# A change to a kernel

A Trainium2 kernel in raw Bass. Each change is traced through the code before it is run; then its result is given, and at the end why.

## The inputs

From the reference program:

~~~python
D_MODEL = 2048
BATCH = 1
SEQ = 256
DEPTH = 1
N_Q_HEADS = 16
N_KV_HEADS = 4
Q_GROUP = N_Q_HEADS // N_KV_HEADS
HEAD_DIM = 128
WINDOW = 128
BLOCK = 128
ATTN_WIDTH = N_Q_HEADS * HEAD_DIM
KV_WIDTH = N_KV_HEADS * HEAD_DIM
SSM_WIDTH = D_MODEL // 2
SSM_GROUP = 16
SSM_GROUPS = SSM_WIDTH // SSM_GROUP
SSM_STATE = 64
DT_MIN = 1e-3
DT_MAX = 1e-1
PEER_HEADS = 8
N_KEYS = 128
N_EXPERTS = N_KEYS * N_KEYS
PEER_QDIM = 256
PEER_HALF = PEER_QDIM // 2
PEER_TOPK = 16
PEER_TOKEN_BLOCK = 128
RMS_EPS = 1e-6
IN_WIDTH = ATTN_WIDTH + 2 * KV_WIDTH + SSM_WIDTH + 2 * D_MODEL
IN_SPLITS = (ATTN_WIDTH, ATTN_WIDTH + KV_WIDTH, ATTN_WIDTH + 2 * KV_WIDTH,
             ATTN_WIDTH + 2 * KV_WIDTH + SSM_WIDTH,
             ATTN_WIDTH + 2 * KV_WIDTH + SSM_WIDTH + D_MODEL)
MIX_WIDTH = D_MODEL
ATTN_WIDTH_2 = MIX_WIDTH // 2
REC_WIDTH = MIX_WIDTH - ATTN_WIDTH_2
N_ATTN_HEADS = 8
V_HEAD_DIM = ATTN_WIDTH_2 // N_ATTN_HEADS
QK_NOPE_DIM = 128
QK_ROPE_DIM = 64
Q_BLOCK = 128
def setup_inputs(seed=0):
    out = dict(first_inputs(seed))
    for name, value in second_inputs(seed + 1).items():
        if name != "x":
            out[name + "_2"] = value
    return out
def setup_inputs(seed=0):
    import zlib
    import numpy as np
    out = dict(_drawn_inputs(seed))
    spreads = {}
    factors = {'mix_norm_g': 3.569,
     'q_norm_g': 6.414,
     'k_norm_g': 6.442,
     'attn_sink': 3.943,
     'ssm_a_re': 64.0,
     'q_norm_g_2': 2.703,
     'k_head_norm_g_2': 2.68,
     'b_rgate_2': 6.192,
     'b_igate_2': 2.901,
     'ffn_norm_g_2': 7.547,
     'ssm_b_re': 2.902,
     'ssm_b_im': 2.893,
     'ssm_c_re': 2.805,
     'ssm_c_im': 2.923,
     'ffn_norm_g': 4.398,
     'conv_b_2': 3.257,
     'attn_out_norm_g_2': 2.903,
     'rec_out_norm_g_2': 2.909}
    for name, (base, spread) in spreads.items():
        noise = np.random.default_rng([zlib.crc32(name.encode()), seed]).standard_normal(out[name].shape)
        drawn = base * np.exp(spread * noise) if base else spread * noise
        out[name] = __import__('jax').numpy.asarray(drawn.astype(out[name].dtype))
    for name, factor in factors.items():
        out[name] = (out[name] * factor).astype(out[name].dtype)
    return out
~~~

## The kernel

This version passes the check below. Parts that the changes do not touch are left out, as marked.

~~~python
from contextlib import ExitStack
import numpy as np
import concourse.bass as bass
from concourse import mybir
F32 = mybir.dt.float32
I32 = mybir.dt.int32
U32 = mybir.dt.uint32
ALU = mybir.AluOpType
ACT = mybir.ActivationFunctionType
AX = mybir.AxisListType.X
ds = bass.ds
P = 128
T = 256
NT = T // P
D = 2048
KD = D // P
SLOTS = 8
SLOT = 2048
KS = 4
EPS = 1e-6
ROUND = 12582912.0
TWO_PI_BELOW = float(np.nextafter(np.float32(2 * np.pi), np.float32(0)))
HUGE = 1e30
NQ, NKV, HD, WINDOW = 16, 4, 128, 128
GQ = NQ // NKV
SSM_W = 1024
SSM_K = SSM_W // P
PAIRS = 4
NKEY, TOPK, PH = 128, 16, 8
UNITS = NT * PH
TOK_G = P // TOPK
GRP = P // TOK_G
RING = 8
GATHERS = 2 * UNITS * TOPK
DENSE = 32
SKIP = 32768
Q_LORA, KV_LORA, ROPE, NH2 = 512, 256, 64, 8
NOPE = 128
QKD = NOPE + ROPE
W_C = Q_LORA + KV_LORA + ROPE
REC = 1024
CONV = 4
LRU_C = 8.0
ROPE_THETA = 10000.0
PI_A, PI_B = 6.28125, 0.0019340515136718750
PI_C = float(2 * np.pi - PI_A - PI_B)
R_U, R_QKV, R_GATE, R_GLU, R_AO, R_WO, R_PQ = 0, 1, 4, 8, 10, 12, 14
R_IN2, R_MID, R_WO2, R_PQ2 = 16, 19, 20, 22
B_U, B_QKV, B_GLU, B_AO, B_WO, B_PQ = 0, 1, 8, 12, 14, 16
B_IN2, B_UQ, B_WO2, B_PQ2 = 20, 23, 27, 31
BC = 128
CHUNKS = 2 * PH
QUERY_SLOTS = (0, 1, 2, 3, 6, 7)
MORE_USES = (1, 1, 1, 1, -2, -2, 0, 0)
def uses(b, r):
    return r + MORE_USES[b] if isinstance(r, int) and r >= R_IN2 else r
def query_slot(i, r_pq):
    b = QUERY_SLOTS[i % 6]
    return b, uses(b, r_pq) + i // 6
class Steps:
    def __init__(self, eng, sem):
        self.eng, self.sem, self.n = eng, sem, 0
    def add(self, ins):
        ins.then_inc(self.sem, 1)
        self.n += 1
        return self.n
    def wait(self, upto=None):
        upto = self.n if upto is None else upto
        if upto:
            self.eng.wait_ge(self.sem, upto)
    def link(self, ins):
        self.add(ins)
        self.wait()
    def clear(self):
        self.wait()
        self.eng.sem_clear(self.sem)
        self.n = 0
def down_place(u, k):
    return TOPK + (u - 1) * 2 * TOPK + 2 * k + 1 if u else k
def up_place(u, g):
# ... lines 81 to 89 stand in the diff
FIRST_UP = 169
def gate_batch_at(n):
    return GATE_AT.get(n)
def up_part_at(n):
    return min(max(n - FIRST_UP, 0) * 3 // 2, 4 * DENSE)
def two_blocks(nc, a, out):
    ctx = ExitStack()
    with ctx:
        def sb(name, cols, dt=F32):
            return ctx.enter_context(nc.sbuf_tensor(name, [P, cols], dt))
        def sem(name):
            return ctx.enter_context(nc.semaphore(name))
        wring = sb("wring", SLOTS * SLOT)
        big = sb("big", SLOTS * SLOT)
        xs = sb("xs", NT * D)
        hs = sb("hs", NT * D)
        ht = sb("ht", KD * T)
        sc = sb("sc", 7168)
        cn = sb("cn", 912)
        wslot = wring[:, :].rearrange("p (s c) -> p s c", s=SLOTS)
        gslot = big[:, :].rearrange("p (s c) -> p s c", s=SLOTS)
        x = xs[:, :].rearrange("p (t c) -> p t c", t=NT)
        h = hs[:, :].rearrange("p (t c) -> p t c", t=NT)
        hT = ht[:, :].rearrange("p (k n) -> p k n", k=KD)
        uT = hs[:, 0:2048].rearrange("p (k n) -> p k n", k=SSM_K)
        yT = hs[:, 2048:4096].rearrange("p (k n) -> p k n", k=SSM_K)
        proj = big[:, 0:14336].rearrange("p (t c) -> p t c", t=NT)
        C_K, C_V, C_GA, C_GB = 2048, 2560, 3072, 5120
        ident = cn[:, 0:128]
        iota_t = cn[:, 128:384]
        mask_b = cn[:, 384:386]
        mask_c = cn[:, 416:544]
        quarter = cn[:, 544:546]
        nslope = cn[:, 546:562]
        sink = cn[:, 562:578]
        nsink = cn[:, 578:594]
        ssm_d = cn[:, 594:602]
        stat = cn[:, 602:634]
        iota16 = cn[:, 128:144]
        ones_c = cn[:, 636:637]
        par = cn[:, 640:752]
        tok_mod = cn[:, 752:760]
        tok_div = cn[:, 760:776]
        col_mask = cn[:, 776:904].rearrange("p (r c) -> p r c", r=4)
        row_a = cn[:, 904:912]
        psum = [ctx.enter_context(nc.psum_tensor(f"bank{i}", [P, 512], F32)) for i in range(8)]
        dense_bank = psum[0:4]
        tb = psum[4:6]
        mb = psum[6:8]
        x_loaded = sem("x_loaded")
        small_loaded = sem("small_loaded")
        wfull = [sem(f"wfull{b}") for b in range(SLOTS)]
        wused = [sem(f"wused{b}") for b in range(SLOTS)]
        pair_evac = [sem(f"pair_evac{g}") for g in range(2)]
        consts_ready = sem("consts_ready")
        gain_loaded = sem("gain_loaded")
        msq_ready = sem("msq_ready")
        rms_ready = sem("rms_ready")
        h_ready = sem("h_ready")
        tb_filled = sem("tb_filled")
        tb_evac = sem("tb_evac")
        dve = sem("dve_steps")
        acs = sem("act_steps")
        pls = sem("pool_steps")
        ssm_loaded = sem("ssm_loaded")
        sp_in = sem("ssm_param_dve")
        sp_act = sem("ssm_param_act")
        sp_t = sem("ssm_param_transposed")
        sp_done = sem("ssm_param_done")
        bc_loaded = sem("bc_loaded")
        ct_done = sem("ct_transposed")
        ct_evac = sem("ct_evacuated")
        bpad_ready = sem("bpad_ready")
        bt_done = sem("bt_transposed")
        bt_evac = sem("bt_evacuated")
        bu_done = sem("bu_done")
        bu_used = sem("bu_used")
        f_ready = sem("phase_ready")
        p_raw = sem("phase_in_turns_ready")
        e_ready = sem("rotation_ready")
# ... lines 170 to 203 left out
        spread_ready = sem("indices_spread")
        turned = sem("indices_turned")
# ... lines 206 to 211 left out
        v_done = sem("weights_turned")
        stat_ready = sem("weight_blocks_ready")
# ... lines 214 to 269 left out
        def cut(base, sizes):
            at, res = base, []
# ... lines 272 to 325 left out
        w_blocks = sub(rBL).rearrange("p (b g c) -> p b g c", b=2, g=GRP)
# ... lines 327 to 389 left out
        def _(sp):
# ... lines 391 to 422 left out
            def dense_experts(layer, r_pq, down_t, up_t):
# ... lines 424 to 432 left out
                for m in range(DENSE):
# ... lines 434 to 438 left out
                    for j in range(4):
                        c, r = divmod(4 * m + j, DENSE)
# ... lines 441 to 472 left out
        def _(pool):
# ... lines 474 to 479 left out
            st.add(pool.affine_select(out=ident, in_=ident, compare_op=ALU.not_equal, fill=1.0, base=0,
                                      pattern=[[-1, P]], channel_multiplier=1))
            st.link(pool.iota(iota_t, pattern=[[1, T]], base=0, channel_multiplier=0,
# ... lines 483 to 503 left out
            st.link(pool.iota(dist, pattern=[[P, NT], [-1, T]], base=0, channel_multiplier=1,
# ... lines 505 to 507 left out
            for sign in (1, -1):
                st.link(pool.affine_select(out=dist, in_=dist, compare_op=ALU.is_ge, fill=HUGE, base=WINDOW,
                                           pattern=[[-sign * P, NT], [sign, T]], channel_multiplier=-sign))
            pool.sem_inc(dist_ready, 1)
            def slot_free(layer, m):
                if m == 6:
                    pool.wait_ge(keys_evac, 4 * (layer + 1))
                elif m == 7:
# ... lines 516 to 519 left out
                if m < TOPK:
                    pool.wait_ge(dots_done, layer * UNITS * TOPK + m + 1)
                elif m >= GATHERS - TOPK:
                    pool.wait_ge(up_used, layer * UNITS * GRP + m - (GATHERS - TOPK) + (UNITS - 1) * GRP + 1)
                elif (m - TOPK) % 2 == 0:
                    pool.wait_ge(up_used, layer * UNITS * GRP + (m - TOPK) // 2 + 1)
                else:
                    pool.wait_ge(dots_done, layer * UNITS * TOPK + TOPK + (m - TOPK) // 2 + 1)
# ... lines 528 to 533 left out
            def popularity_constants(layer):
# ... lines 535 to 537 left out
                st.link(pool.iota(chan, pattern=[[0, 1]], base=0, channel_multiplier=1,
                                  allow_small_or_imprecise_dtypes=True))
                st.link(pool.affine_select(out=below, in_=below, compare_op=ALU.is_gt, fill=0.0, base=0,
                                           pattern=[[-1, P]], channel_multiplier=1))
                pool.sem_inc(pop_const, 1)
            def gathers(layer, down, up):
                base = layer * UNITS
                for u in range(UNITS + 1):
                    for k in range(TOPK):
                        if u:
                            if k == 0:
                                pool.wait_ge(stage_t_ready, base + u)
                            i = (u - 1) * GRP + k
                            fetch(layer, up_place(u - 1, k), up, u_idx[:, i:i + 1])
                        if u < UNITS:
                            if k == 0:
                                pool.wait_ge(stage_ready, base + u + 1)
                            i = u * TOPK + k
# ... lines 556 to 566 left out
            for lo in (0, 2 * P):
                st.link(pool.affine_select(out=causal[:, lo:lo + P], in_=causal[:, lo:lo + P], compare_op=ALU.is_ge,
                                           fill=-HUGE, base=0, pattern=[[-1, P]], channel_multiplier=1))
# ... lines 570 to 573 left out
        def _(pe):
            def dense_slot(b, r, lhs, used, kt=KD, w_cols=512):
                g, per = b // 4, kt // KS
                if b % per == 0 and used is not None:
# ... lines 578 to 587 left out
            def dense_slot_T(b, r, rhs, used):
                g = b // 4
                if b % 4 == 0 and used is not None:
# ... lines 591 to 648 left out
            def ssm_tile(k):
                at = (0, 3, 5, 6, 7)
                slots = [divmod(7 * k + i, SLOTS) for i in range(7)]
# ... lines 652 to 777 left out
            def turn_early(n):
                pe.wait_ge(spread_ready, n + 1)
                pe.matmul(tb[0][:, 256:256 + GRP], sub(rCA)[:, 0:P], tok_div, start=True, stop=True).then_inc(turned, 1)
            def query_chunk(layer, r_pq, b_pq, i):
# ... lines 782 to 784 left out
                for part in range(4):
# ... lines 786 to 794 left out
                    elif part == 0:
                        key_scores(layer, b_pq, i - 1)
                    elif (i, part) == (6, 1):
# ... lines 798 to 800 left out
                    elif (i, part) == (8, 2):
                        sum_squares(layer, 1)
                    elif (i, part) == (9, 1):
                        turn_sums(layer)
                    elif (i, part) == (9, 3):
                        list_product(layer)
                    elif i in (11, 13) and part == 2:
                        turn_early(layer * UNITS + i // 2 - 5)
# ... lines 809 to 815 left out
            def down_quarter(layer, i):
                r, part = divmod(i, 4)
# ... lines 818 to 827 left out
            def up_part(layer, i):
                c, r = divmod(i, DENSE)
                m = i // 4
                if i == 0:
                    pe.wait_ge(dd_evac, (layer + 1) * (DENSE // 2))
                    pe.wait_ge(gate_evac, (layer + 1) * GRP)
# ... lines 834 to 842 left out
            def turn_indices(n):
                pe.wait_ge(spread_ready, n + 1)
                pe.matmul(turn_bank[:, 0:GRP], sub(rCA)[:, 0:P], tok_div, start=True, stop=True).then_inc(turned, 1)
            def turn_weights(n):
                pe.wait_ge(wrep_ready, n + 1)
                pe.matmul(turn_bank[:, GRP:2 * GRP], sub(rWR), tok_div, start=True, stop=True).then_inc(v_done, 1)
            def turn_selections(layer, t):
                pe.wait_ge(stage_t_ready, layer * UNITS + (t + 1) * PH)
                if t:
                    pe.wait_ge(gate_evac, layer * GRP + GRP // 2)
# ... lines 853 to 869 left out
            def turn_gates(layer, b):
                n = layer * GRP + b
# ... lines 872 to 877 left out
            def row_sums(layer, u, g):
                m, j = up_place(u, g), g // 4
                if g == 0:
                    pe.wait_ge(stat_ready, layer * UNITS + u + 1)
# ... lines 882 to 889 left out
            def expert_products(layer):
                base = layer * UNITS
                pe.wait_ge(stage_t_ready, base + 2)
                for i in range(quarter_at(0)):
                    down_quarter(layer, i)
                for u in range(UNITS + 1):
                    for g in range(GRP):
                        n = u * GRP + g
                        if u and g == 0:
                            turn_weights(base + u - 1)
                        if gate_batch_at(n - 1) is not None and gate_batch_at(n - 1) % 2:
                            turn_gates(layer, gate_batch_at(n - 1) // 2)
                        if gate_batch_at(n) is not None:
                            dense_gates(layer, gate_batch_at(n))
                        if turned_at(n) is not None:
                            turn_indices(base + turned_at(n))
# ... lines 906 to 1016 left out
        def _(act):
# ... lines 1018 to 1080 left out
            def ssm_tile(k):
                done_after = {0: 1, 1: 3, 2: 3, 3: 5, 4: 5, 5: 7, 6: 7}
                ends = [divmod(7 * k + i, SLOTS) + (done_after[i],) for i in range(7) if (7 * k + i) % 4 == 3]
# ... lines 1084 to 1086 left out
                for s in range(8):
# ... lines 1088 to 1090 left out
                    if k * 8 + s + 1 < 8 * SSM_K:
                        raw_phase(*divmod(k * 8 + s + 1, 8))
# ... lines 1093 to 1129 left out
                    nmax = nmax_u[u % NB]
                    act.wait_ge(nmax_ready, j * UA + u + 3)
                    act.activation(prob[:, u % NB, :], prob[:, u % NB, :], ACT.Exp, bias=nmax,
                                   accum_out=sum_u[u % NB]).then_inc(p_exp, 1)
                    act.activation(sink_u[u % NB], sink[:, ds(j * GQ + u % GQ, 1)], ACT.Exp,
                                   bias=nmax).then_inc(p_exp, 1)
                exps(0)
                for u in range(UA):
                    if u + 1 < UA:
                        exps(u + 1)
                    act.wait_ge(pt_done, j * UA + u + 1)
                    act.wait_ge(o_done, j * UA + u + 1)
                    act.activation(probT[:, u % 2].rearrange("p k n -> p (k n)"),
                                   pt_bank[:, 0:T], ACT.Copy).then_inc(pt_evac, 1)
                act.wait_ge(wused[4 * g + 3], r + 1)
                act.wait_ge(glu_used, used)
                for t in range(NT):
                    act.activation(glu_sg[:, t, :], dense_bank[2 + t][:, :], ACT.Sigmoid).then_inc(pair_evac[1], 1)
            with act.Fori(0, NKV // 2) as i:
                for g in range(2):
                    attention_head(i * 2 + g, g, i + R_GLU, i * 4 + g * 2 + 2)
            gate_sigmoid(C_GA)
            evac_tiles()
            def peer_soft(u, b):
                act.wait_ge(topk_v, u + 1)
                act.activation(sub(rGT)[:, b * TOPK:(b + 1) * TOPK], sub(rTP)[:, b * TOPK:(b + 1) * TOPK], ACT.Exp,
                               bias=sub(rSS)[:, b:b + 1], accum_out=sub(rSS)[:, 2 + b:3 + b]).then_inc(topk_e, 1)
            def peer_head(layer, g, keys, r_pq, gain_after):
                act.wait_ge(x_ready, gain_after)
                act.dma_start(gain, g.partition_broadcast(P)).then_inc(gain_loaded, 16)
                for s in range(2):
                    act.dma_start(key_n[:, :, s, :], keys[s].rearrange("h k d -> k h d")).then_inc(keys_loaded, 16)
                norm_rms(1 + 2 * layer)
                evac_tiles()
                for n in range(4):
                    act.wait_ge(keys_t, 4 * layer + n + 1)
                    act.activation(keyT[n // 2][:, n % 2 * 4:n % 2 * 4 + 4, :].rearrange("p j c -> p (j c)"),
                                   tb[n % 2][:, :], ACT.Copy).then_inc(keys_evac, 1)
                for i in range(CHUNKS):
                    b, r = query_slot(i, r_pq)
                    act.wait_ge(wused[b], r + 1)
                    if i >= 3:
                        act.wait_ge(sk_done, CHUNKS * layer + i - 2)
                    act.activation(pqT[:, i % 3, :], dense_bank[i % 4][:, 0:T], ACT.Copy).then_inc(
                        pair_evac[i % 4 // 2], 1)
                    act.wait_ge(sk_done, CHUNKS * layer + i + 1)
                    act.activation(score_of[:, :, i % PH, i // PH, :],
                                   mb[i % 2][:, 0:T].rearrange("p (t c) -> p t c", t=NT), ACT.Copy).then_inc(sk_evac, 1)
                    if i in (9, 10):
                        peer_soft(layer * UNITS + i - 9, i - 9)
            def dense_gelu(layer, p):
                act.wait_ge(sdn_used, layer * DENSE + 2 * p + 2)
                act.activation(dense_w[:, 2 * p:2 * p + 2, :].rearrange("p r n -> p (r n)"), dense_out[p % 2][:, :],
                               ACT.Gelu).then_inc(dd_evac, 1)
            def second_one_hots(layer, hb):
                n = layer * NT * GATE_N + hb
                t, c = hb // GATE_N, hb % GATE_N * GATE_T
                if hb % GATE_N == 0:
                    act.wait_ge(sel_ready, 2 * (layer * NT + t + 1))
                if n:
                    act.wait_ge(hot_mm, n)
                i2, gate, minus = ([row[:, c + i:c + i + 1] for i in range(GATE_T)]
                                   for row in (selT[:, t, 1], selT[:, t, 2], tok_sel[:, t, 0]))
                for i in range(GATE_T):
                    ins = act.activation(hot_b[:, i, :], iota_t[:, 0:P], ACT.Abs, scale=-1.0, bias=i2[i])
                st.link(ins)
                for i in range(GATE_T):
                    ins = act.activation(hot_b[:, i, :], hot_b[:, i, :], ACT.Relu, scale=minus[i], bias=gate[i])
                ins.then_inc(hot_ready, 1)
            def copy_gates(layer, b):
                n = layer * GRP + b
                act.wait_ge(hot_mm, 2 * n + 2)
                if n:
                    act.wait_ge(gate_done, n)
                act.activation(gate_sb, dense_out[b % 2][:, :], ACT.Copy).then_inc(gate_copied, 1)
            def row_gelu(n, b):
                act.wait_ge(dots_done, (n + 1) * TOPK)
                act.activation(sub(rGE)[:, b * TOPK:(b + 1) * TOPK], sub(rAC)[:, b * TOPK:(b + 1) * TOPK],
                               ACT.Gelu).then_inc(gelu_ready, 1)
            def peer_units(layer):
# ... lines 1210 to 1217 stand in the diff
                        if gate_batch_at(n) is not None and gate_batch_at(n) % 2:
                            copy_gates(layer, gate_batch_at(n) // 2)
                        if gate_batch_at(n + 1) is not None:
                            second_one_hots(layer, gate_batch_at(n + 1))
                    row_gelu(base + u, u % 2)
            peer_head(0, a["ffn_norm_g"][0], (a["peer_sub_keys_1"][0], a["peer_sub_keys_2"][0]), R_PQ, 8)
            peer_units(0)
            act.wait_ge(x_ready, 16)
            act.dma_start(gain, a["mix_norm_g_2"][0].partition_broadcast(P)).then_inc(gain_loaded, 16)
            rows = 0
            for name in ("conv_w_2", "conv_b_2", "b_rgate_2", "b_igate_2", "lru_lambda_2", "attn_out_norm_g_2",
                         "rec_out_norm_g_2"):
                src = (a[name][0].rearrange("j (k p) -> (j k) p", p=P) if name == "conv_w_2"
                       else a[name][0].rearrange("(k p) -> k p", p=P))
                n = src.shape[0]
                act.dma_start(par_rows[rows:rows + n, :], src).then_inc(par_loaded, 16)
                rows += n
            for dst, name in ((g_cq, "q_norm_g_2"), (g_ckv, "kv_norm_g_2"), (g_qh, "q_head_norm_g_2"),
                              (g_kh, "k_head_norm_g_2")):
                act.dma_start(dst, a[name][0].partition_broadcast(P)).then_inc(rope_loaded, 16)
            act.dma_start(pos_i, a["positions_2"][0].rearrange("(t p) -> p t", p=P),
                          allow_slow_non_contiguous=True).then_inc(rope_loaded, 16)
            norm_rms(2)
            evac_tiles()
            for g, name in enumerate(("w_rgate_2", "w_igate_2")):
                act.dma_start(w_gates[:, g], a[name][0].rearrange("h i j -> i h j")).then_inc(gates_loaded, 16)
            act.wait_ge(ang_ready, 1)
            act.activation(trig, ang, ACT.Sin, scale=TWO_PI_BELOW).then_inc(trig_ready, 1)
            act.wait_ge(par_ready, 1)
            act.activation(lp[:, 0:8], lam, ACT.Abs).then_inc(lam_act, 1)
            act.wait_ge(lam_act, 1)
            act.activation(lp[:, 8:16], lp[:, 0:8], ACT.Exp, scale=-1.0).then_inc(lam_act, 1)
            for g in range(2):
                n = 512 if g == 0 else W_C - 512
                dense_evac(R_IN2, g, c2, g * 512, n)
            act.wait_ge(c_msq, 1)
            act.activation(stat[:, 20:24], stat[:, 16:20], ACT.Sqrt).then_inc(c_rms, 1)
            def evac_T(r, g, dst):
                act.wait_ge(wused[4 * g + 3], uses(4 * g + 3, r) + 1)
                for c in range(2):
                    act.activation(dst[:, 4 * g + 2 * c:4 * g + 2 * c + 2, :],
                                   dense_bank[2 * g + c][:, :].rearrange("p (k n) -> p k n", k=2),
                                   ACT.Copy).then_inc(pair_evac[g], 1)
            evac_T(R_IN2 + 1, 0, xrT)
            evac_T(R_IN2 + 1, 1, xrT)
            evac_T(R_IN2 + 2, 0, ygT)
            for hh in range(NH2):
                act.wait_ge(gate_mm, hh + 1)
                for g, (dst, bias) in enumerate(((rr_g, b_rg), (ii_g, b_ig))):
                    act.activation(k3(dst)[:, hh, :], mb[hh % 2][:, g * T:(g + 1) * T], ACT.Sigmoid,
                                   bias=bias[:, hh:hh + 1]).then_inc(gate_act, 1)
            act.wait_ge(lam_dve, 1)
            act.wait_ge(gate_act, 16)
            for hh in range(NH2):
                act.activation(k3(th_g)[:, hh, :], k3(rr_g)[:, hh, :], ACT.Tanh,
                               scale=neg_c[:, hh:hh + 1]).then_inc(lru_act, 1)
            act.wait_ge(lru_act, 8)
            for hh in range(NH2):
                act.activation(k3(rr_g)[:, hh, :], k3(rr_g)[:, hh, :], ACT.Exp,
                               scale=neg_c[:, hh:hh + 1]).then_inc(lru_act, 1)
            evac_T(R_IN2 + 2, 1, ygT)
            for t in range(NT):
                for n_tr, lo in ((4, 0), (2, 4)):
                    n = batches[0]
                    act.wait_ge(tb_filled, n + 1)
                    act.activation(cT[:, lo:lo + n_tr, t * P:(t + 1) * P],
                                   tb[n % 2][:, 0:n_tr * P].rearrange("p (k n) -> p k n", k=n_tr),
                                   ACT.Copy).then_inc(tb_evac, 1)
                    batches[0] += 1
            act.wait_ge(lru_dve, 1)
            act.activation(th_g, th_g, ACT.Sqrt, scale=-1.0).then_inc(lru_act, 1)
            act.wait_ge(pair_evac[1], 2 * B_UQ)
            act.activation(ygT, ygT, ACT.Gelu).then_inc(lru_act, 1)
            q2f = q2.rearrange("p t h c -> p t (h c)")
            kv2f = kv2.rearrange("p t h c -> p t (h c)")
            def up_evac(b):
                act.wait_ge(wused[b], uses(b, R_MID) + 1)
                dst, col = (q2f, b * 512) if b < 3 else (kv2f, (b - 3) * 512)
                for t in range(NT):
                    act.activation(dst[:, t, col:col + 512], dense_bank[2 * (b % 2) + t][:, :],
# ... lines 1298 to 1344 left out
        def _(v):
# ... lines 1346 to 1473 left out
            st.add(v.tensor_reduce(row_a, ident.rearrange("p (i k) -> p i k", k=TOPK), AX, ALU.add))
# ... lines 1475 to 1573 left out
            def choose_keys(layer, u, s):
                val, iu = sub(rV), usub(rIU)
                src, alt = kscore[:, u * 256 + s * P:u * 256 + (s + 1) * P], sub(rW2)[:, s * P:(s + 1) * P]
                c = 16 * s
                if u < PH:
                    v.wait_ge(sk_evac, CHUNKS * layer + PH * s + u + 1)
                st.link(v.max(val[:, c:c + 8], src))
                st.add(v.max_index(iu[:, c:c + 8], val[:, c:c + 8], src))
                st.link(v.match_replace(alt, val[:, c:c + 8], src, -HUGE))
                st.link(v.max(val[:, c + 8:c + 16], alt))
                st.link(v.max_index(iu[:, c + 8:c + 16], val[:, c + 8:c + 16], alt))
# ... lines 1585 to 1608 left out
            def choose_pairs(u):
                val, cand = sub(rV), sub(rCA)
                b = u % 2
                c3 = cand.rearrange("p (a b) -> p a b", a=TOPK)
                st.link(v.tensor_tensor(c3, val[:, 0:16].unsqueeze(2).broadcast_to([P, 16, 16]),
                                        val[:, 16:32].unsqueeze(1).broadcast_to([P, 16, 16]), ALU.add))
                top = sub(rTP)[:, b * TOPK:(b + 1) * TOPK]
# ... lines 1616 to 1622 left out
            def decode(unit, u):
                b, t, hd = u % 2, u // PH, u % PH
                iu, p2, pos = usub(rIU), usub(rP2), usub(rPU)
                cols = slice(hd * TOPK, (hd + 1) * TOPK)
                mine = slice(u * TOPK, (u + 1) * TOPK)
# ... lines 1628 to 1631 left out
                for s in range(2):
                    hot = sub((rW2, rCB)[s]).rearrange("p (a b) -> p a b", a=TOPK)
# ... lines 1634 to 1641 left out
                match = sc[:, rW2[0]:rCA[1]].rearrange("p (k r) -> p k r", k=TOPK)
                st.link(v.tensor_tensor(match, tok_sel[:, t, 0, cols].unsqueeze(2).broadcast_to([P, TOPK, DENSE]),
                                        dense_keys.unsqueeze(1).broadcast_to([P, TOPK, DENSE]), ALU.is_equal))
# ... lines 1645 to 1647 left out
                v.tensor_tensor(sub(rCA)[:, 0:P].rearrange("p (i k) -> p i k", i=TOK_G),
                                sub(rIM).unsqueeze(1).broadcast_to([P, TOK_G, TOPK]),
                                tok_mod.unsqueeze(2).broadcast_to([P, TOK_G, TOPK]),
# ... lines 1651 to 1654 left out
                st.link(v.tensor_scalar(gate, sub(rGT)[:, b * TOPK:(b + 1) * TOPK], sub(rSS)[:, 4 + b:5 + b], None,
# ... lines 1656 to 1658 left out
            def collect(unit, u):
                v.wait_ge(turned, unit + 1)
                rows = tb[0][:, 256:256 + GRP] if u < 2 else turn_bank[:, 0:GRP]
                v.tensor_copy(u_idx[:, u * GRP:(u + 1) * GRP], rows).then_inc(stage_t_ready, 1)
            def row_dot(layer, u, k):
                m, n = down_place(u, k), (layer * UNITS + u) * TOPK + k
                if n:
                    v.wait_ge(dots_done, n)
                v.wait_ge(row_full[m % RING], 16 * (layer * (GATHERS // RING) + m // RING + 1))
                i = u % 2 * TOPK + k
                v.tensor_tensor_reduce(dot_out, gslot[:, m % RING, :], h[:, u // PH, :], 1.0, 0.0, ALU.mult, ALU.add,
                                       sub(rAC)[:, i:i + 1]).then_inc(dots_done, 1)
            def spread_weights(n, u):
                b = u % 2
                v.wait_ge(gelu_ready, n + 1)
                st.link(v.tensor_tensor(sub(rWT), gate_m[:, u * TOPK:(u + 1) * TOPK],
                                        sub(rGE)[:, b * TOPK:(b + 1) * TOPK], ALU.mult))
                v.tensor_tensor(sub(rWR).rearrange("p (i k) -> p i k", i=TOK_G),
                                sub(rWT).unsqueeze(1).broadcast_to([P, TOK_G, TOPK]),
                                tok_mod.unsqueeze(2).broadcast_to([P, TOK_G, TOPK]),
                                ALU.mult).then_inc(wrep_ready, 1)
            def weight_blocks(n, u):
                if n >= 2:
                    v.wait_ge(up_used, (n - 1) * GRP)
                v.wait_ge(v_done, n + 1)
                v.tensor_tensor(
                    w_blocks[:, u % 2].rearrange("p (q r) c -> p q r c", q=4),
                    turn_bank[:, GRP:2 * GRP].rearrange("p (q r) -> p q r", q=4).unsqueeze(3)
                    .broadcast_to([P, 4, 4, 32]),
                    col_mask.unsqueeze(1).broadcast_to([P, 4, 4, 32]), ALU.mult).then_inc(stat_ready, 1)
            def add_row_sums(layer, t, j):
                rows = slice(32 * j, 32 * j + 32)
                v.wait_ge(up_used, (layer * UNITS + t * PH + PH - 1) * GRP + 4 * j + 4)
                for q in range(4):
                    xc = x[rows, t, q * 512:(q + 1) * 512]
                    v.tensor_tensor(xc, acc_bank[j][32 * q:32 * q + 32, :], xc, ALU.add).then_inc(acc_used, 1)
                v.wait_ge(acc_used, 4 * (layer * 8 + t * 4 + j + 1))
                v.sem_inc(x_rows, 4)
            def add_dense(layer, c):
                v.wait_ge(sup_used, layer * DENSE + (c + 1) * (DENSE // 4))
                for t in range(NT):
                    xc = x[:, t, c * 512:(c + 1) * 512]
                    v.tensor_tensor(xc, dense_out[t][:, :], xc, ALU.add).then_inc(du_evac, 1)
                v.wait_ge(du_evac, 8 * layer + 2 * c + 2)
                v.sem_inc(x_dense, 2)
            def take_selections(layer, t):
                v.wait_ge(sel_done, layer * NT + t + 1)
                v.tensor_scalar(tok_sel[:, t, 0, :], gate_bank[:, 2 * P:3 * P], -1.0, None, ALU.mult).then_inc(sel_ready, 1)
                v.tensor_copy(selT[:, t].rearrange("p a n -> p (a n)"), gate_bank[:, 0:3 * P]).then_inc(sel_ready, 1)
            def first_one_hots(layer, hb):
                n = layer * NT * GATE_N + hb
                t, c = hb // GATE_N, hb % GATE_N * GATE_T
                if hb % GATE_N == 0:
                    v.wait_ge(sel_ready, 2 * (layer * NT + t + 1))
                if n:
                    v.wait_ge(hot_mm, n)
                v.tensor_tensor(hot_a, selT[:, t, 0, c:c + GATE_T].unsqueeze(2).broadcast_to([P, GATE_T, DENSE]),
                                dense_keys.unsqueeze(1).broadcast_to([P, GATE_T, DENSE]),
                                ALU.is_equal).then_inc(hot_ready, 1)
            def take_gates(layer, b):
                v.wait_ge(gate_done, layer * GRP + b + 1)
                if b == 0:
                    v.wait_ge(dd_evac, (layer + 1) * (DENSE // 2))
                w = dense_w[:, :, b * 16:(b + 1) * 16]
                v.tensor_tensor(w, gate_bank[:, 0:16 * DENSE].rearrange("p (n r) -> p r n", r=DENSE), w,
                                ALU.mult).then_inc(gate_evac, 1)
            def peer_units(layer):
                base = layer * UNITS
                v.wait_ge(h_ready, 4 * (layer + 1))
                choose_keys(layer, 0, 0)
                square_scores(layer, 0)
                square_scores(layer, 1)
                rank_keys(layer)
                choose_keys(layer, 0, 1)
                list_keys(layer)
                choose_pairs(0)
                decode(base, 0)
                for s in range(2):
                    choose_keys(layer, 1, s)
                collect(base, 0)
                choose_pairs(1)
                decode(base + 1, 1)
                for u in range(UNITS + 1):
                    for k in range(TOPK):
                        n = u * TOPK + k
                        if u < UNITS:
# ... lines 1745 to 1761 stand in the diff
                        hb = gate_batch_at(n - 2)
                        if hb is not None and hb % (16 // GATE_T) == 16 // GATE_T - 1:
                            take_gates(layer, hb // (16 // GATE_T))
                        if gate_batch_at(n + 1) is not None:
                            first_one_hots(layer, gate_batch_at(n + 1))
                        if u in (PH, UNITS) and k % 4 == 0 and k:
                            add_row_sums(layer, u // PH - 1, k // 4 - 1)
                        if u == PH + 1 and k == 0:
                            add_row_sums(layer, 0, 3)
                        for c in range(4):
                            if up_part_at(n - 1) < DENSE * (c + 1) <= up_part_at(n):
                                add_dense(layer, c)
                    if u < UNITS:
                        spread_weights(base + u, u)
                    st.clear()
                add_row_sums(layer, 1, 3)
                v.wait_ge(x_rows, 32 * (layer + 1))
                v.wait_ge(x_dense, 8 * (layer + 1))
            norm(1)
            peer_units(0)
            v.sem_inc(x_ready, 8)
            norm(2)
            v.wait_ge(rope_loaded, 16 * 5)
            v.wait_ge(inv_ready, 1)
            st.link(v.tensor_copy(pos_f, pos_i))
            a0, a1, n0 = ang[:, 0], ang[:, 1], rnd[:, 0]
            for t in range(NT):
                st.add(v.tensor_scalar(a0[:, t, :], inv_freq, pos_f[:, t:t + 1], None, ALU.mult))
            st.wait()
            st.link(v.tensor_scalar(n0, a0, float(1 / (2 * np.pi)), None, ALU.mult))
            st.link(v.tensor_scalar(n0, n0, ROUND, -ROUND, ALU.add, ALU.add))
            for part in (PI_A, PI_B, PI_C):
                st.link(v.scalar_tensor_tensor(a0, n0, -part, a0, ALU.mult, ALU.add))
            st.link(v.tensor_scalar(a0, a0, float(1 / (2 * np.pi)), None, ALU.mult))
            st.link(v.tensor_scalar(a1, a0, 0.25, None, ALU.add))
            st.link(v.tensor_scalar(rnd, ang, ROUND, -ROUND, ALU.add, ALU.add))
            v.tensor_tensor(ang, ang, rnd, ALU.subtract).then_inc(ang_ready, 1)
            v.wait_ge(par_t, 1)
            v.tensor_copy(par[:, 0:80], mb[0][:, 0:80]).then_inc(par_ready, 1)
            v.wait_ge(lam_act, 2)
            e_, z_ = lp[:, 8:16], lp[:, 16:24]
            st.link(v.tensor_scalar(z_, e_, 2.0, None, ALU.add))
            st.link(v.reciprocal(z_, z_))
            st.link(v.tensor_tensor(z_, z_, e_, ALU.mult))
            st.link(v.tensor_tensor(lp[:, 0:8], z_, z_, ALU.mult))
            st.link(v.tensor_scalar(neg_c, lp[:, 0:8], 1 / 17, 1 / 15, ALU.mult, ALU.add))
            for odd in (13, 11, 9, 7, 5, 3, 1):
                st.link(v.tensor_tensor(neg_c, neg_c, lp[:, 0:8], ALU.mult))
                st.link(v.tensor_scalar(neg_c, neg_c, 1 / odd, None, ALU.add))
            st.link(v.scalar_tensor_tensor(neg_c, neg_c, 2.0, z_, ALU.mult, ALU.mult))
            st.link(v.tensor_scalar(e_, lam, -1.0, 0.0, ALU.mult, ALU.max))
            st.link(v.tensor_tensor(neg_c, neg_c, e_, ALU.add))
            v.tensor_scalar(neg_c, neg_c, -LRU_C, None, ALU.mult).then_inc(lam_dve, 1)
            for g in range(2):
                v.wait_ge(pair_evac[g], 2 * B_IN2 + 2)
            junk = big[:, 12928:13440]
            for t in range(NT):
                for g, (lo, hi) in enumerate(((0, Q_LORA), (Q_LORA, Q_LORA + KV_LORA))):
                    n = hi - lo
                    st.link(v.tensor_tensor_reduce(junk[:, 0:n], c2[:, t, lo:hi], c2[:, t, lo:hi], 1.0, 0.0,
                                                   ALU.mult, ALU.add, stat[:, 12 + 2 * t + g:13 + 2 * t + g]))
                    ins = v.tensor_scalar(stat[:, 16 + 2 * t + g:17 + 2 * t + g],
                                          stat[:, 12 + 2 * t + g:13 + 2 * t + g], 1.0 / n, EPS, ALU.mult, ALU.add)
                    if t == 1 and g == 1:
                        ins.then_inc(c_msq, 1)
                    else:
                        st.link(ins)
            v.wait_ge(c_rms, 1)
            st.link(v.reciprocal(stat[:, 12:16], stat[:, 20:24]))
            for t in range(NT):
                for g, (lo, hi) in enumerate(((0, Q_LORA), (Q_LORA, Q_LORA + KV_LORA))):
                    st.add(v.scalar_tensor_tensor(c2[:, t, lo:hi], c2[:, t, lo:hi],
                                                  stat[:, 12 + 2 * t + g:13 + 2 * t + g], (g_cq, g_ckv)[g],
                                                  ALU.mult, ALU.mult))
            st.wait()
            v.sem_inc(c_ready, 1)
            for g in range(2):
                v.wait_ge(pair_evac[g], 2 * B_IN2 + 4)
            for k in range(8):
                st.add(v.tensor_scalar(xcT[:, k, :], xrT[:, k, :], conv_w[:, 24 + k:25 + k], conv_b[:, k:k + 1],
# ... lines 1842 to 1996 left out
~~~

## The check

Each version is built for the chip and then run in the instruction-level simulator with its race detector on. The run must end, and the outputs must be finite and agree with the reference within bounds. A version can fail by a data race, a semaphore race, a deadlock, NaN or inf, wrong values, a read of memory that it has not written, or a refusal by the build. The simulator fills memory that was never written with NaN and refuses most reads of bytes that still belong to an earlier tile.

## Change 1, to the kernel above

~~~diff
--- before.py
+++ after.py
@@ -81,9 +81,12 @@
     return TOPK + u * 2 * TOPK + 2 * g if u < UNITS - 1 else GATHERS - TOPK + g
 def quarter_at(n):
     return min(4 + max(n - TOPK, 0) * 3 // 2, 4 * DENSE)
+def ahead_at(n):
+    u, part = divmod(n - TOPK, 4)
+    return (u + 2, part) if n >= TOPK and u + 2 < UNITS else (None, part)
 def turned_at(n):
-    u, g = divmod(n, GRP)
-    return 2 * u + g // 8 if u and g % 8 == 7 and 2 * u + g // 8 < UNITS else None
+    u, part = ahead_at(n)
+    return u if part == 3 else None
 GATE_T = 8
 GATE_N = P // GATE_T
 GATE_AT = {101 + 2 * i: i for i in range(GATE_N)} | {136 + 2 * i: GATE_N + i for i in range(GATE_N)}
@@ -1210,8 +1213,9 @@
                 base = layer * UNITS
                 for u in range(UNITS):
                     for k in range(TOPK):
-                        n, ahead = u * TOPK + k, 2 * u + k // 8
-                        if k % 8 == 4 and u and ahead < UNITS:
+                        n = u * TOPK + k
+                        ahead, part = ahead_at(n)
+                        if ahead is not None and part == 1:
                             peer_soft(base + ahead, ahead % 2)
                         for p in range(max(quarter_at(n - 2), 0) // 8, max(quarter_at(n - 1), 0) // 8):
                             dense_gelu(layer, p)
@@ -1745,17 +1749,18 @@
                             row_dot(layer, u, k)
                         if u and k == 0:
                             weight_blocks(base + u - 1, u - 1)
-                        ahead, part = 2 * u + k // 8, k % 8
                         if n == 4:
                             collect(base + 1, 1)
-                        if part == 4 and 3 <= ahead <= UNITS:
-                            collect(base + ahead - 1, ahead - 1)
-                        if u and ahead < UNITS:
-                            if part in (0, 2):
-                                choose_keys(layer, ahead, part // 2)
-                            elif part == 4:
+                        if turned_at(n - 2) is not None:
+                            collect(base + turned_at(n - 2), turned_at(n - 2))
+                        ahead, part = ahead_at(n)
+                        if ahead is not None:
+                            if part == 0:
+                                choose_keys(layer, ahead, 0)
+                                choose_keys(layer, ahead, 1)
+                            elif part == 1:
                                 choose_pairs(ahead)
-                            elif part == 6:
+                            elif part == 2:
                                 decode(base + ahead, ahead)
                         if n in (85, 135):
                             take_selections(layer, int(n == 135))
~~~

### Trace

1. The hunks in order.
 - Helpers: new `ahead_at(n)`; `turned_at(n)` now derives from it. It drives `turn_indices` on the PE (rCA, `turn_bank[:, 0:GRP]`, `spread_ready`, `turned`).
 - ACT `peer_units`: `peer_soft` moves to `part == 1` (rTP, rGT, rSS, `topk_v`, `topk_e`).
 - DVE `peer_units`: `collect`, `choose_keys`, `choose_pairs` and `decode` move (`turn_bank`, `u_idx`, rV, rIU, rW2, rCA, `tok_sel`, `stage_t_ready`, `spread_ready`).

2. Values. UNITS = 16, TOPK = GRP = 16. `divmod(n - 16, 4)` gives:
 - n = 16..19: unit 2, parts 0..3
 - n = 20..23: unit 3
 - n = 44..47: unit 9
 - n = 68..71: unit 15
 - n = 72: u + 2 = 16, so None

 For n < 16, `n >= TOPK` is false and the unit is None even where part is 3, so `turned_at` gives None. Units 2 to 15 each occur once, in order. All three engines use the same function, so counts agree. `base + turned_at(n)` is only reached when it is not None. Both names exist before use.

3. Does each collect match its turn? The PE turns unit 2 at n = 19, unit 3 at 23, unit 15 at 71. DVE has `if turned_at(n - 2) is not None`, so it collects at n = 21, 25, ..., 73. `collect(base + 1, 1)` stays at n = 4, so `stage_t_ready` still rises in unit order. `v.wait_ge(turned, unit + 1)` expects sequential turns: units 0 and 1 come from `turn_early`, then 2 onward. Counts agree, and 73 lies within DVE's loop.

4. Is rCA overwritten while the PE reads it? Decode(2) at n = 18 writes `sub(rCA)[:, 0:P]`, and the PE reads it at n = 19. DVE at n = 20 runs `choose_keys(3, 0)` and `(3, 1)`, which write rV, rIU and rW2 halves, not rCA. The next rCA write is `choose_pairs(3)` at n = 21, and the collect stands above it in that step with its wait on `turned`. For unit 9, decode is at 46, turn at 47, keys(10) at 48, collect at 49 before choose_pairs(10). Closed by the wait in `collect`. After unit 15 nothing printed writes rCA until the next layer, and collect at 73 has waited.

5. `choose_keys` for s = 0 and s = 1 now run back to back. The first ends in `st.link`, which also covers its earlier `st.add`. The second uses columns 16..31 and the other rW2 half. The prologue's loop has the same form for unit 1. Decode(u) reads rIU before keys(u + 1) writes it two steps later on DVE; choose_pairs(u) also reads rV before that. Same-engine hazards on DVE need a completion wait or an explicit drain; some decode tail instructions are left out, but decode(u) is followed by keys(u + 1) in the old order too, with only row_dot, gate work or spreads between. Reading rIU happens before printed linked instructions such as the `match` compare, whose `st.link` covers prior adds.

6. `turn_bank` is shared by indices and weights: can the PE write while DVE reads?
 - n = 16: `turn_weights(0)`, and DVE `weight_blocks` reads. The next PE write is at n = 19, after `spread_ready` from decode at DVE n = 18, which follows that read with linked steps in between.
 - n = 31: turn_indices(5). n = 32: turn_weights(1) after `wrep_ready`, raised by DVE at the end of n = 31. DVE last read the bank at n = 29, earlier in its queue. Then weight_blocks reads at 32 after `v_done`, which the PE increments after the index matmul, in order; collect(5) is at 33. The next PE write, at 35, waits for decode(6) at DVE 34, behind both reads.
 - Last: turn 71, collect 73, then turn_weights at 80 behind `wrep_ready` from 79.

 At most one index product is outstanding, and no PE write overlaps a DVE read. The weights product at 32 writes columns 16..31, while uncollected indices are in 0..15. `start=True` clears bits, not data, as the PSUM page of the Trainium skill states, so the indices stay.

7. rTP, rGT and rSS. choose_pairs(u) at part 1 raises `topk_v`; ACT `peer_soft` waits for it, writes half b = u % 2 and raises `topk_e`. Decode follows at part 2. The decode wait on `topk_e` is in the left-out lines; its count is indexed by unit, which is unchanged. Half b is reused by u + 2, eight steps later, after decode(u). Spreads read `gate_m`, indexed by `u * TOPK`, and rGE, not rGT.

8. Deadlock on DVE, ACT and PE? Take decode(3), DVE n = 22. It needs ACT's peer_soft(3) at n = 21. ACT's earlier work includes `dense_gelu(0)` at n = 20, as quarter_at(19) = 8. That needs down quarters scheduled for the PE by about n = 19 (the issuing line is left out). PE at 19 waits for decode(2), DVE n = 18, and decode(2) needs only ACT n = 17, where no gelu has come yet. Every edge points to an earlier step.
 - PE pair p needs the evacuation of pair p - 2, about four steps back on ACT.
 - DVE at k = 0 needs the PE's turn_weights of the same n, which needs only DVE's end of the previous unit and ACT's `row_gelu` there. ACT's last peer_soft before that is at k = 13, already served.

9. Deadlock through the ring? collect(2) at DVE n = 21 needs the PE at n = 19, so row_sums g = 0..2 on gathers m = 16, 18, 20. Slots m % 8 = 0, 2, 4 were held by downs m = 8, 10, 12 of unit 0, all dotted. Gathers 17 and 19 need m = 9 and 11, also dotted. row_dot(1, 5), m = 27, has m = 26 issued before it, which needs up_used for m = 18, PE n = 17. No cycle. The pool's `stage_t_ready` and `stage_ready` waits are met earlier than before, since collects and decodes moved forward.

10. Is anything written too early? Unit 15 is decoded at n = 70 instead of 118. `u_idx` columns are `u * GRP`, `gate_m` columns `u * TOPK`, `tok_sel` is indexed by t and head. So units 8 to 15 write t = 1 while t = 0 waits for n = 85; take_selections(0) writes `tok_sel[:, 0]` only. In layer 1, gathers and one-hots of layer 0 are finished before `x_rows` and `x_dense` let DVE go on. The down index buffer's write line is left out, but it is fetched by unit and k. Scores: keys(7, 1) waits for the sixteenth evacuation of the layer, before any unit from 8 up, whose guard is absent.

11. The `st` counter between clears now holds four units' steps instead of two, roughly 140. The Trainium skill does not say a limit, and nothing printed suggests one near. `clear` waits first, and no other engine waits on it.

12. Forecast: nothing found. The riskiest access is the PE's rCA read and `turn_bank` write at the tighter spacing. It is closed by `v.wait_ge(turned, unit + 1)` in a collect placed before `choose_pairs`, and by the `spread_ready` wait in `turn_indices`. The remaining risk lies in unseen parts of decode and the PE loop. A pass is expected.

Verdict before the run: it passes the check (chance of passing: 87 in 100).

### Result

The version passed the check. It also gave the right result on a Trainium2 chip.

## Why change 1 passed

A near version failed with a data race:

~~~text
PsumBankConflict: PSUM bank conflict (core 0): DVE READ(bank6) and the earlier PE WRITE(bank6) both use PSUM bank 6, partitions 0-31, and nothing orders them: the earlier instruction is PE instruction #2086 and engine DVE is only synchronized with PE instructions through #2085.
Prior Instruction I-12163 :  PE Matmult wait:S[indices_spread]>=6 out=[dt.float32@bank6_set:[[512, 128], [1, 16]]] in=[dt.float32@cn_set+760:[[912, 128], [1, 16]], dt.float32@sc_set+256:[[7168, 128], [1, 128]]] start_tensor_calc=True stop_tensor_calc=True tile_size=(128, 128) tile_position=(0, 0)  update:S[indices_turned]++1
[cut]
~~~

From that version to this one:

~~~diff
--- before.py
+++ after.py
@@ -86,6 +86,6 @@
     return (u + 2, part) if n >= TOPK and u + 2 < UNITS else (None, part)
 def turned_at(n):
-    u, part = ahead_at(n - 4)
-    return u if u is not None and part == 0 else None
+    u, part = ahead_at(n)
+    return u if part == 3 else None
 GATE_T = 8
 GATE_N = P // GATE_T
@@ -1216,5 +1216,5 @@
                         n = u * TOPK + k
                         ahead, part = ahead_at(n)
-                        if ahead is not None and part == 2:
+                        if ahead is not None and part == 1:
                             peer_soft(base + ahead, ahead % 2)
                         for p in range(max(quarter_at(n - 2), 0) // 8, max(quarter_at(n - 1), 0) // 8):
@@ -1756,9 +1756,10 @@
                         ahead, part = ahead_at(n)
                         if ahead is not None:
-                            if part < 2:
-                                choose_keys(layer, ahead, part)
+                            if part == 0:
+                                choose_keys(layer, ahead, 0)
+                                choose_keys(layer, ahead, 1)
+                            elif part == 1:
+                                choose_pairs(ahead)
                             elif part == 2:
-                                choose_pairs(ahead)
-                            else:
                                 decode(base + ahead, ahead)
                         if n in (85, 135):
~~~

The weak spot is `turn_bank`. At every n divisible by 16, from n = 16 on, the PE runs `turn_weights` and DVE's `weight_blocks` reads `turn_bank[:, GRP:2 * GRP]` after `v.wait_ge(v_done, n + 1)`. That wait covers only PE work up to the weights product.

Here `return u if part == 3 else None` puts index turns at n = 19, 23, ..., 71, never a multiple of 16. `turn_indices(5)` is issued at n = 31 and the weights product at 32, so `v_done` covers both. The next bank write, at n = 35, waits for `spread_ready` from decode(6), which follows `weight_blocks` on DVE.

The near version's `ahead_at(n - 4)` with `part == 0` put unit 5 at n = 32. There `turn_indices` comes after `turn_weights`, so it could write while `weight_blocks` read. Its own wait, `indices_spread>=6`, does not follow that read. The message fits: a 16-column product into bank 6, PE #2086, with DVE synchronized only through #2085. The reader is unnamed, but is very likely `weight_blocks`.

Different columns do not help: the PSUM page says to guard by bank and quadrant, and the message applies the same rule.

The trace in hindsight. Step 6 decided it, ordering the turn at 31, the weights product at 32 and the next write at 35.

Step 5: "with only row_dot, gate work or spreads between" is false in detail; where a decode at k = 14 is followed by the next keys at k = 0, `weight_blocks` also runs between them. It does not touch rIU.

Step 8: "Every edge points to an earlier step" is false; `weight_blocks` needs `turn_weights` of the same n, as its own last lines say.

Step 10: "instead of 118" is false; the old decode of unit 15 came at u = 7, k = 14, so n = 126. "writes `tok_sel[:, 0]` only" is false; `take_selections` also writes `selT[:, t]`.

Step 11's "roughly 140" is a guess, since the steps of decode are left out. Steps 5, 7, 8 and 10 lean partly on left-out decode, PE or index-buffer lines. The pass settles, for the simulator, the doubts about decode's tail, the step counter and deadlock.

To carry over. When a software-pipelined schedule moves a PE write into a PSUM bank that another product shares, list the steps where both products fall together, and check that the reader's semaphore covers the last PE write issued there, even if the columns differ.
